# A change to a kernel

A Trainium2 kernel in raw Bass. Each change is traced through the code before it is run; then its result is given, and at the end why.

## The inputs

From the reference program:

~~~python
D_MODEL = 1024
BATCH = 1
SEQ = 512
DEPTH = 1
CHUNK = 64
N_MEM = 256
RWKV_WIDTH = D_MODEL // 2
RWKV_HEAD = 64
RWKV_HEADS = RWKV_WIDTH // RWKV_HEAD
LORA_W = 32
LORA_A = 32
LORA_G = 96
LNX_EPS = 64e-5
SWA_WIDTH = D_MODEL - RWKV_WIDTH
SWA_HEAD = 64
SWA_Q_HEADS = SWA_WIDTH // SWA_HEAD
SWA_KV_HEADS = 2
SWA_REP = SWA_Q_HEADS // SWA_KV_HEADS
WINDOW = 128
WIN_CHUNKS = WINDOW // CHUNK
WIN = WIN_CHUNKS * CHUNK
N_BUCKETS = 32
MAX_DISTANCE = 128
MEM_HEADS = 4
MEM_HEAD = D_MODEL // MEM_HEADS
N_KEYS = 128
N_EXPERTS = N_KEYS * N_KEYS
PEER_HEADS = 8
PEER_TOPK = 16
PEER_DKEY = 256
PEER_HALF = PEER_DKEY // 2
PEER_BLOCK = 128
RMS_EPS = 1e-6
NEG_INF = -1e30
RWKV_SPLITS = (RWKV_WIDTH, RWKV_WIDTH, RWKV_WIDTH, LORA_W, LORA_A, LORA_G)
RWKV_COLS = sum(RWKV_SPLITS)
SWA_Q_COLS = SWA_Q_HEADS * SWA_HEAD
SWA_KV_COLS = SWA_KV_HEADS * SWA_HEAD
SWA_COLS = SWA_Q_COLS + 2 * SWA_KV_COLS
IN_COLS = RWKV_COLS + SWA_COLS
~~~

The reference program's inputs, by name, type and shape:

~~~text
x: float32 [1, 512, 1024]
mem: float32 [1, 256, 1024]
g_mix: float32 [1, 1024]
w_in: float32 [1, 1024, 2464]
mu_shift: float32 [1, 1696]
w0: float32 [1, 512]
w_up: float32 [1, 32, 512]
a0: float32 [1, 512]
a_up: float32 [1, 32, 512]
g_up: float32 [1, 96, 512]
k_k: float32 [1, 512]
k_a: float32 [1, 512]
r_k: float32 [1, 8, 64]
lnx_w: float32 [1, 512]
lnx_b: float32 [1, 512]
sinks: float32 [1, 8]
rel_bias: float32 [32, 8]
w_out: float32 [1, 1024, 1024]
g_mem: float32 [1, 1024]
g_memkv: float32 [1, 1024]
w_mq: float32 [1, 1024, 1024]
w_mkv: float32 [1, 1024, 2048]
w_mo: float32 [1, 1024, 1024]
g_ffn: float32 [1, 1024]
w_pq: float32 [1, 1024, 2048]
sub_keys: float32 [1, 8, 2, 128, 128]
expert_u: float32 [1, 16384, 1024]
expert_v: float32 [1, 16384, 1024]
g_final: float32 [1024]
~~~

## The kernel

This version passes the check below. Parts that the changes do not touch are left out, as marked.

~~~python
from contextlib import ExitStack, contextmanager
import concourse.bass as bass
import numpy as np
from concourse import mybir
F32 = mybir.dt.float32
F32R = mybir.dt.float32r
U32 = mybir.dt.uint32
ALU = mybir.AluOpType
ACT = mybir.ActivationFunctionType
AX = mybir.AxisListType.X
P = 128
D = 1024
KD = D // P
T = 512
NT = T // P
NMEM = 256
RW = 512
NF = RW // P
HEADS = 8
HD = 64
CH = 64
NC = T // CH
LW, LA, LG = 32, 32, 96
PAD = 96
WIN = 128
KEYS = P + CH
BUCKETS = 32
MH, MHD = 4, 256
TOPK = 16
NKEYS = 128
PH = 8
RMS_EPS = 1e-6
LNX_EPS = 64e-5
NEG = -1e30
LOWEST = -3.0e38
DECAY = float(np.exp(-0.5))
SWA_SCALE = HD ** -0.5
MEM_SCALE = MHD ** -0.5
COLS = 52992
C_W0, C_A0, C_KK, C_KA, C_RK, C_LW, C_LB = (4 * i for i in range(7))
C_MU = 28
C_GMIX, C_GMEM, C_GKV = 42, 50, 58
N_PAR = 66
C_OMU, C_OKA = 66, 80
N_PARX = 84
K_ID, K_ONES, K_MASK, K_LVL, K_IOTA, K_ID64 = 0, 128, 256, 768, 1536, 1552
N_CON = 1616
SLIPS = 0, 3, 12, 13
LEVELS = 6
SLAB = 2304
NSLAB = 3
SLABS_IN = [("w_in", 256)] * 3 + [("w_in", 288)] + [("w_in", 256)] * 6
N_IN = len(SLABS_IN)
N_MK, N_MV, N_WO, N_MQ, N_MO = 4, 4, 4, 4, 4
S_MK = N_IN
S_MV = S_MK + N_MK
S_WO = S_MV + N_MV
S_MQ = S_WO + N_WO
S_MO = S_MQ + N_MQ
N_SLABS = S_MO + N_MO
class Arena:
    def __init__(self, t):
        self.t = t
    def at(self, col, *dims):
        n = int(np.prod(dims))
        v = self.t[:, col:col + n]
        if len(dims) == 2:
            v = v.rearrange("p (a b) -> p a b", b=dims[1])
        if len(dims) == 3:
            v = v.rearrange("p (a b c) -> p a b c", b=dims[1], c=dims[2])
        return v
class Memory:
    def __init__(self, nc, arena, start):
        at = Arena(arena).at
        def rounded(name, col, *dims):
            return nc.alloc_sbuf_tensor_at(name, [P, *dims], F32R, offset=start + 4 * col)[...]
        def parts(name, hi, lo):
            return tuple([rounded(f"{name}_{part}{k}", c + T * k, T) for k in range(KD)]
                         for part, c in (("hi", hi), ("lo", lo)))
# ... lines 80 to 82 left out
        self.sinks = at(col, 8)
        self.stat = at(col + 8, 84)
        col = 1792
        self.yT = at(col, KD, T)
# ... lines 87 to 90 left out
        big = NF * T
        self.ident = self.con[:, K_ID:K_ID + P]
        self.ones = self.con[:, K_ONES:K_ONES + P]
        self.mask = self.con[:, K_MASK:K_MASK + 4 * P]
# ... lines 95 to 118 left out
        def w1_alpha(q, t, i):
            lo, hi = b[3] + 256 * q + HD * i, b[10] + RW * t + HD * (4 * q + i)
            return arena[:, lo:2 * hi - lo].rearrange("p (a x) -> p a x", a=2)[:, :, 0:HD]
# ... lines 122 to 127 left out
        self.xsq = at(b[8], D)
        self.hid0 = at(b[14], D)
        self.qT = at(b[8], NF, T)
        self.kpad = at(b[15], 2, 2, T)
        self.vs = at(b[16] + KD * T + SLAB, NT, P)
        self.vT = at(b[16] + KD * T + SLAB + T, T)
        self.bias = at(b[10] + SLAB - big, HEADS, KEYS)
        self.pb = at(b[11], HEADS, 256)
        self.pt = at(b[12], 4, 4, P)
        self.kmT = at(b[0], KD, NMEM)
        self.vm = at(b[1], 2, D)
        self.memx = at(b[13], 2, D)
        self.memT = at(b[12], KD, NMEM)
        self.km0 = at(u + 2 * big, KD, NMEM)
        self.vm0 = at(u + 2 * big + 2048, 2, D)
        self.x1 = at(b[2], NT, D)
        self.mT = parts("mT", 1792, b[4])
        self.y_parts = parts("y", b[10], b[8])
        self.w_hi_mem = [rounded(f"w_hi_mem{i}", b[16] + 2048 * i, 2048) for i in range(2)]
        self.xn = at(b[8], NT, D)
        self.qmT = at(b[10], KD, T)
        self.pm = at(b[12], 4, NMEM)
        self.pmT = at(b[13], 2, T)
        self.square = at(b[12], D)
        self.oT = parts("oT", 1792, b[14])
        w = base - NSLAB * SLAB
        assert w == 1792 + KD * T
        self.htok = at(1792, NT, D)
        self.tT = at(w, KD, T)
        self.pslab = [at(b[12 + i] + 1024, KD, P) for i in range(2)]
        self.skT = at(b[6], 2 * PH, NKEYS)
        self.gf = at(b[7], D)
        self.gff = at(b[7] + D, D)
        self.x2 = self.x1
        self.ring = [at(b[i], 2 * D) for i in (0, 1, 4, 5, 8, 9, 10, 11)]
        c = b[16]
        self.qp = at(c, 2, T)
        self.sc = at(c + 1024, NT, 256)
        self.xs = at(c + 2048, D)
        self.cand = at(c + 3072, TOPK, TOPK)
        self.hot = at(c + 3072 + 256, TOPK, TOPK)
        self.cand2 = at(c + 3072 + 512, 256)
        self.s2 = at(c + 3072 + 768, P)
        c = c + 3072 + 896
# ... lines 172 to 186 left out
def signals(nc, shared, block, names):
    own = {n: nc.alloc_semaphore(name=f"{block}_{n}") for n in names.split()}
    yield shared | own
    nc.clear_and_free_semaphores(list(own.values()))
    nc.all_engine_barrier()
def chain(eng, sem):
    n = [0]
    def link(ins):
        n[0] += 1
        ins.then_inc(sem, 1)
        eng.wait_ge(sem, n[0])
    return link
def spread(v, dim, n):
    v = v.unsqueeze(dim)
    shape = list(v.shape)
    shape[dim] = n
    return v.to_broadcast(shape)
def load_slabs(sp, S, slabs, first, last):
    for n in range(first, last):
        dst, src = slabs[n]
        if n >= NSLAB:
            sp.wait_ge(*slab_used(S, n - NSLAB))
        sp.dma_start(dst, src).then_inc(S[f"slab{n % NSLAB}"], 16)
# ... lines 210 to 225 left out
def high_part(act, S, slabs, w_hi, n, base):
    whole = slabs[n][0]
    slab_landed(act, S, n)
    if n - 2 >= base:
        act.wait_ge(*slab_used(S, n - 2))
    act.activation(w_hi[n % 2][:, 0:whole.shape[1]], whole, ACT.Copy).then_inc(S["w_hi"], 1)
def low_parts(pool, S, slabs, w_hi, w_lo, first, last, base):
    for n in range(first, last):
        whole = slabs[n][0]
        pool.wait_ge(S["w_hi"], n - base + 1)
        width = whole.shape[1]
        pool.tensor_tensor(w_lo[n % NSLAB][:, 0:width], whole, w_hi[n % 2][:, 0:width].bitcast(F32),
                           ALU.subtract).then_inc(S["w_lo"], 1)
def split_matmul(pe, out, w, x, start, stop):
    pe.matmul(out, w[0], x[0], start=start, stop=False)
    pe.matmul(out, w[0], x[1], start=False, stop=False)
    return pe.matmul(out, w[1], x[0], start=False, stop=stop)
def slab_landed(pe, S, n):
    pe.wait_ge(S[f"slab{n % NSLAB}"], 16 * (n // NSLAB + 1))
def block_mix(nc, m, ps, S, dram, slabs):
    proj_act = 7
    with nc.Block() as block:
        @block.sync
        def _(sp):
# ... lines 250 to 253 left out
            load_slabs(sp, S, slabs, 0, NSLAB)
            sp.dma_start(m.bias, dram["bias"]).then_inc(S["bias"], 16)
            sp.dma_start(m.sinks, dram["sinks"].to_broadcast([P, HEADS])).then_inc(S["bias"], 16)
            sp.wait_ge(S["zeros"], 1)
            sp.dma_start(m.lora_w[0:LW, :], dram["lora"][0:LW, :]).then_inc(S["lora"], 16)
# ... lines 259 to 263 left out
        def _(pool):
# ... lines 265 to 275 left out
            pool.memset(m.pb[:, :, 0:CH], 0.0).then_inc(S["pad"], 1)
            pool.wait_ge(S["bias"], 32)
            pool.wait_ge(S["pad"], 1)
            pool.memset(m.bias[0:CH, :, WIN:KEYS], NEG).then_inc(S["pad"], 1)
            pool.wait_ge(S["pad"], 2)
            pool.memset(m.bias[CH:P, :, 0:CH], NEG).then_inc(S["pad"], 1)
            pool.wait_ge(S["pad"], 3)
            low_parts(pool, S, slabs, m.w_hi_mix, m.w_lo, 1, N_IN, 0)
# ... lines 284 to 291 left out
            def free(n):
                if n >= 2:
                    k = n - 2
                    if k < proj_act:
                        pe.wait_ge(S["proj_a"], k + 1)
                    else:
                        pe.wait_ge(S["proj_d"], k - proj_act + 1)
            def project(n, slab, w, lo):
                hi = m.w_hi_mix[slab % 2][:, 0:KD * w].rearrange("p (k c) -> p k c", k=KD)
                low = m.w_lo[slab % NSLAB][:, 0:KD * w].rearrange("p (k c) -> p k c", k=KD)
                pe.wait_ge(S["w_lo"], slab + 1)
                free(n)
                for k in range(KD):
                    if n == 0:
                        pe.wait_ge(S["hT_d"], k + 1)
                    last = split_matmul(pe, ps[:, n % 2, :], (hi[:, k, lo:lo + P], low[:, k, lo:lo + P]),
                                        (m.hT[0][k], m.hT[1][k]), k == 0, k == KD - 1)
                last.then_inc(S["proj_ps"], 1)
# ... lines 310 to 359 left out
        def _(act):
            for t in range(NT):
                act.wait_ge(S[f"x_in{t}"], 16)
                act.activation(m.xsq, m.xin[:, t, :], ACT.Square, accum_out=m.stat[:, t:t + 1]).then_inc(S["ss"], 1)
                act.wait_ge(S["ss"], t + 1)
            high = lambda n: high_part(act, S, slabs, m.w_hi_mix, n, 0)
            act.wait_ge(S["var"], 1)
            act.activation(m.stat[:, 4:8], m.stat[:, 4:8], ACT.Sqrt).then_inc(S["rstd"], 1)
            high(0)
            act.wait_ge(S["par"], 16)
            for k in range(KD):
# ... lines 371 to 373 left out
                act.activation(m.hT[0][k], ps[:, k, :], ACT.Copy,
                               scale=m.par[:, C_GMIX + k:C_GMIX + k + 1]).then_inc(S["hT_a"], 1)
            act.wait_ge(S["mem_in"], 16)
            for t in range(2):
                act.wait_ge(S["ss"], NT + t)
                act.activation(m.hid0, m.memx[:, t, :], ACT.Square, accum_out=m.stat[:, 56 + t:57 + t]).then_inc(S["ss"], 1)
            act.wait_ge(S["var"], 2)
            act.activation(m.stat[:, 58:60], m.stat[:, 58:60], ACT.Sqrt).then_inc(S["rstd"], 1)
            for n in range(proj_act):
                act.wait_ge(S["proj_ps"], n + 1)
# ... lines 384 to 395 left out
            def unshifted(n, dst, rows, c):
                act.wait_ge(S["proj_ps"], n + 1)
                act.activation(dst, ps[0:rows, n % 2, :], ACT.Copy,
                               scale=m.par[0:rows, C_OMU + c:C_OMU + c + 1]).then_inc(S["part"], 1)
            unshifted(7, m.wa[0:LW + LA, :], LW + LA, 12)
            unshifted(8, m.gd[0:LG, :], LG, 13)
# ... lines 402 to 404 left out
            for t in range(NT):
                lo = P if t == 0 else CH
                act.wait_ge(S["negm"], t + 1)
                for h in range(HEADS):
                    act.activation(m.pb[:, h, lo:256], m.pb[:, h, lo:256], ACT.Exp, bias=m.stat[:, 16 + h:17 + h],
                                   accum_out=m.stat[:, 24 + h:25 + h])
                act.activation(m.stat[:, 32:40], m.stat[:, 40:48], ACT.Exp).then_inc(S["exps"], 1)
                for i in range(3):
                    f = 3 * t + i
# ... lines 414 to 424 left out
        def _(dve):
            link = chain(dve, S["dve_mix"])
            dve.wait_ge(S["ss"], NT)
            link(dve.tensor_scalar(m.stat[:, 8:12], m.stat[:, 0:4], 1.0 / D, RMS_EPS, ALU.mult, ALU.add))
            dve.reciprocal(m.stat[:, 4:8], m.stat[:, 8:12]).then_inc(S["var"], 1)
            dve.wait_ge(S["par"], 16)
            dve.tensor_scalar(m.par[:, C_OMU:C_OMU + 14], m.par[:, C_MU:C_MU + 14], -1.0, 1.0, ALU.mult, ALU.add)
# ... lines 432 to 442 left out
            link(dve.tensor_scalar(m.stat[:, 60:62], m.stat[:, 56:58], 1.0 / D, RMS_EPS, ALU.mult, ALU.add))
            dve.reciprocal(m.stat[:, 58:60], m.stat[:, 60:62]).then_inc(S["var"], 1)
            dve.wait_ge(S["rstd"], 2)
            for t in range(2):
                dve.tensor_scalar(m.memx[:, t, :], m.memx[:, t, :], m.stat[:, 58 + t:59 + t], None, ALU.mult)
            parts = [0]
            def shift(n, dst, rows, c):
                parts[0] += 1
                dve.wait_ge(S["part"], parts[0])
                dve.scalar_tensor_tensor(dst[:, 1:T], ps[0:rows, n % 2, 0:T - 1], m.par[0:rows, C_MU + c:C_MU + c + 1],
                                         dst[:, 1:T], ALU.mult, ALU.add).then_inc(S["proj_d"], 1)
# ... lines 454 to 457 left out
            for t in range(NT):
# ... lines 459 to 469 left out
                dve.tensor_tensor(dif, m.sinks, mx, ALU.subtract)
                dve.tensor_scalar(negm, mx, -1.0, None, ALU.mult).then_inc(S["negm"], 1)
                dve.wait_ge(S["exps"], t + 1)
                link(dve.tensor_tensor(den, den, esink, ALU.add))
                link(dve.reciprocal(den, den))
# ... lines 475 to 484 left out
def block_rwkv(nc, m, ps, S, dram, slabs):
    def heads(q):
        return range(4 * q, 4 * q + 4)
    def rows(h):
        return slice(HD * (h % 2), HD * (h % 2 + 1))
    def cols(h):
        return slice(HD * h, HD * (h + 1))
    def of_chunk(c):
        return slice(CH * c, CH * (c + 1))
    def bank(q, i):
        return 3 * q + i % 3
    RB, AB, RK, AK = range(4)
# ... lines 497 to 501 left out
    def walk(unit, slip):
        for t in range(NT):
            for n, (step, level) in enumerate(steps):
                for q in range(2):
                    unit(t, q, step, level)
                if t > 0 and n in slip_at:
                    slip(t - 1, slip_at[n])
        for i in range(4):
            slip(NT - 1, i)
    with nc.Block() as block:
        @block.sync
        def _(sp):
            load_slabs(sp, S, slabs, N_IN + NSLAB, S_WO + NSLAB)
            sp.wait_ge(S["km"], KD)
            sp.dma_start(dram["km_spill"], m.km0.rearrange("p a b -> p (a b)")).then_inc(S["spill"], 16)
            sp.wait_ge(S["vm"], 2)
            sp.dma_start(dram["vm_spill"], m.vm0.rearrange("p a b -> p (a b)")).then_inc(S["spill"], 16)
        @block.tensor
        def _(pe):
# ... lines 521 to 543 left out
            def weights(n, k):
                slab_landed(pe, S, n)
                return m.slab[n % NSLAB][:, 0:2048].rearrange("p (k c) -> p k c", k=k)
            def mem_keys(n):
                w = weights(S_MK + n // 2, KD)
                if n >= 2:
                    pe.wait_ge(S["km"], n - 1)
                for k in range(KD):
                    last = pe.matmul(ps[:, 4 + n % 2, 0:NMEM], w[:, k, P * (n % 2):P * (n % 2 + 1)], m.memT[:, k, :],
                                     start=(k == 0), stop=(k == KD - 1))
                last.then_inc(S["km_ps"], 1)
# ... lines 555 to 571 left out
            for f in range(NF):
# ... lines 573 to 577 left out
                pe.matmul(ps[:, 6 + f % 2, :], m.ones, m.t1[:, f, :], start=True, stop=True).then_inc(S["bon_ps"], 1)
            pe.wait_ge(S["vm"], 2)
            for n in range(4 * NT):
                src = (m.kk, m.en, m.v, m.t1)[n // NT]
# ... lines 582 to 703 left out
        def _(act):
            act.activation(m.wa[0:LW, :], m.wa[0:LW, :], ACT.Tanh).then_inc(S["lora_in"], 1)
            act.activation(m.gd[0:LG, :], m.gd[0:LG, :], ACT.Sigmoid).then_inc(S["lora_in"], 1)
            for n in range(3 * NF):
                f, kind = n // 3, n % 3
                act.wait_ge(S["lora_ps"], n + 1)
                if kind < 2:
                    c = (C_W0, C_A0)[kind] + f
                    act.activation((m.sg, m.aa)[kind][:, f, :], ps[:, n % 4, :], ACT.Sigmoid,
                                   bias=m.par[:, c:c + 1]).then_inc(S["lora_out"], 1)
                else:
                    act.activation(m.gg[:, f, :], ps[:, n % 4, :], ACT.Copy).then_inc(S["lora_out"], 1)
# ... lines 716 to 725 left out
            def keys_out(n):
                act.wait_ge(S["km_ps"], n + 1)
                act.activation(m.km0[:, n, :], ps[:, 4 + n % 2, 0:NMEM], ACT.Copy).then_inc(S["km"], 1)
            for f in range(NF):
                act.wait_ge(S["nrm_ps"], f + 1)
# ... lines 731 to 734 left out
            act.wait_ge(S["lprev"], 1)
            act.activation(m.sg, m.sg, ACT.Exp, scale=-DECAY).then_inc(S["eprev"], 1)
            act.wait_ge(S["kk_n"], 1)
            act.activation(m.en, m.ll, ACT.Exp, scale=DECAY).then_inc(S["eneg"], 1)
            act.wait_ge(S["eneg"], 1)
            act.activation(m.ll, m.ll, ACT.Exp, scale=-DECAY).then_inc(S["epos"], 1)
            for half in range(2):
                act.wait_ge(S["vm_ps"], 2 * half + 2)
                act.activation(m.vm0[:, :, 512 * half:512 * (half + 1)], ps[:, 2 * half:2 * half + 2, :],
                               ACT.Copy).then_inc(S["vm"], 1)
            for n in range(0, 4 * NT, 2):
                act.wait_ge(S["tok_ps"], n + 1)
# ... lines 747 to 776 left out
            def slip(t, i):
                if i == 2:
                    act.wait_ge(S["oc"], t + 1)
                    act.activation(m.sq, m.ob, ACT.Square).then_inc(S["sq"], 1)
                    act.wait_ge(S["lnv"], t + 1)
                    act.activation(m.stat[:, 8:16], m.stat[:, 8:16], ACT.Sqrt).then_inc(S["lnr"], 1)
                elif i == 3:
                    act.wait_ge(S["ln_ps"], t + 1)
                    for f in range(NF):
                        last = act.activation(m.yT[:, f, P * t:P * (t + 1)], ps[:, 7, P * f:P * (f + 1)], ACT.Identity,
                                              scale=m.par[:, C_LW + f:C_LW + f + 1], bias=m.par[:, C_LB + f:C_LB + f + 1])
                    last.then_inc(S["ya"], 1)
            walk(unit, slip)
        @block.gpsimd
        def _(pool):
            pool.wait_ge(S["spill"], 32)
            def unit(t, q, step, level):
                if step == "join":
                    n = (LEVELS - 1) * t + level - 1
                    pool.wait_ge(S[f"score{q}"], 4 * (t + 1))
                    if n >= 2:
                        pool.wait_ge(S[f"y_ps{q}"], n - 1)
                    pool.tensor_tensor(m.bl[q][level % 2], m.g[q][:, :, AB, :], spread(m.lvl[level], 1, 4),
                                       ALU.mult).then_inc(S[f"bl{q}"], 1)
            walk(unit, lambda t, i: None)
        @block.vector
        def _(dve):
# ... lines 804 to 858 left out
            def unit(t, q, step, level):
                if step == "scores":
# ... lines 861 to 867 left out
                    link(dve.tensor_tensor(m.xt[q], m.g[q][:, :, AB, :], spread(m.lvl[0], 1, 4), ALU.mult))
                    dve.tensor_tensor(m.xt[q], m.xt[q], spread(m.ident, 1, 4), ALU.add).then_inc(S[f"xt{q}"], 1)
                elif step == "grow":
                    n = (LEVELS - 1) * t + level
# ... lines 872 to 892 left out
            def slip(t, i):
                mu, var, rs = m.stat[:, 0:8], m.stat[:, 16:24], m.stat[:, 8:16]
                tok = slice(P * t, P * (t + 1))
                if i < 2:
# ... lines 897 to 900 left out
                elif i == 2:
# ... lines 902 to 906 left out
                    link(last)
                    link(dve.tensor_reduce(mu, m.ob, AX, ALU.add))
                    link(dve.tensor_scalar(mu, mu, 1.0 / HD, None, ALU.mult))
                    dve.tensor_tensor(m.ob, m.ob, spread(mu, 2, HD), ALU.subtract).then_inc(S["oc"], 1)
                    dve.wait_ge(S["sq"], t + 1)
                    link(dve.tensor_reduce(var, m.sq, AX, ALU.add))
                    link(dve.tensor_scalar(var, var, 1.0 / HD, LNX_EPS, ALU.mult, ALU.add))
                    dve.reciprocal(rs, var).then_inc(S["lnv"], 1)
# ... lines 915 to 922 left out
def block_memory(nc, m, ps, S, dram, slabs):
    ss, rstd = m.stat[:, 0:8], m.stat[:, 8:16]
    def column(v, k, c):
        return m.par[:, c + k:c + k + 1]
    with nc.Block() as block:
        @block.sync
        def _(sp):
            sp.dma_start(m.x1, dram["x"].rearrange("(t p) d -> p t d", p=P)).then_inc(S["x1_in"], 16)
            load_slabs(sp, S, slabs, S_WO + NSLAB, S_MQ + NSLAB)
            sp.wait_ge(S["spill"], 32)
            sp.dma_start(m.kmT.rearrange("p a b -> p (a b)"), dram["km_spill"]).then_inc(S["km_in"], 16)
            sp.dma_start(m.vm.rearrange("p a b -> p (a b)"), dram["vm_spill"]).then_inc(S["km_in"], 16)
            sp.dma_start(m.gff, dram["g_ffn"].to_broadcast([P, D])).then_inc(S["peer_in"], 16)
            sp.dma_start(m.skT, dram["sub_keys"]).then_inc(S["peer_in"], 16)
            sp.dma_start(m.gf, dram["g_final"].to_broadcast([P, D])).then_inc(S["peer_in"], 16)
            load_slabs(sp, S, slabs, S_MQ + NSLAB, N_SLABS)
            for p in range(2):
                sp.dma_start(m.pslab[p], dram["w_pq"][:, 1024 * p:1024 * (p + 1)]).then_inc(S[f"pq_in{p}"], 16)
        @block.tensor
        def _(pe):
            def weights(n, k):
                pe.wait_ge(S["w_lo"], n - S_WO)
                return [v[:, 0:2048].rearrange("p (k c) -> p k c", k=k)
                        for v in (m.w_hi_mem[n % 2], m.w_lo[n % NSLAB])]
            def rows_product(first, count, src, banks, sem):
                for n in range(count):
                    half, ks = n // 2, n % 2
                    whole = first + n == S_WO
                    if whole:
                        slab_landed(pe, S, S_WO)
                        w = m.slab[S_WO % NSLAB][:, 0:2048].rearrange("p (k c) -> p k c", k=4)
                    else:
                        w = weights(first + n, 4)
                        if first + n == S_WO + 1:
                            pe.wait_ge(S["y_lo"], KD)
                    for t in range(NT):
                        for k in range(4):
                            o = ps[:, banks[half] + t, :]
                            start, stop = ks == 0 and k == 0, ks == 1 and k == 3
                            tok = slice(P * t, P * (t + 1))
                            if whole:
                                last = pe.matmul(o, m.yT[:, 4 * ks + k, tok], w[:, k, :], start=start, stop=stop)
                            else:
                                last = split_matmul(pe, o, [v[4 * ks + k][:, tok] for v in src],
                                                    [v[:, k, :] for v in w], start, stop)
                        if first + n == N_SLABS - 1:
                            last.then_inc(S["x2_ps"], 1)
                    if first + n < N_SLABS - 1:
                        last.then_inc(S[sem], 1)
            rows_product(S_WO, N_WO, m.y_parts, (4, 0), "wo_ps")
            pe.wait_ge(S["x1"], 2 * NT)
            pe.wait_ge(S["xn2"], NT)
            for k in range(KD):
                for t in range(NT):
                    last = pe.transpose(ps[:, k, P * t:P * (t + 1)], m.xn[:, t, P * k:P * (k + 1)], m.ident)
                last.then_inc(S["mT_ps"], 1)
            pe.wait_ge(S["mT_d"], KD)
            for n in range(KD):
                w = weights(S_MQ + n // 2, KD)
                if n >= 2:
                    pe.wait_ge(S["qm"], n - 1)
                for k in range(KD):
                    last = split_matmul(pe, ps[:, 4 + n % 2, :], [v[:, k, P * (n % 2):P * (n % 2 + 1)] for v in w],
                                        [v[k] for v in m.mT], k == 0, k == KD - 1)
                last.then_inc(S["mq_ps"], 1)
            pe.wait_ge(S["qm"], KD)
            pe.wait_ge(S["km_in"], 32)
            def scores(h):
                for t in range(NT):
                    if h > 0:
                        pe.wait_ge(S["mexp"], NT * (h - 1) + t + 1)
                    for k in range(2):
                        last = pe.matmul(ps[:, t, 0:NMEM], m.qmT[:, 2 * h + k, P * t:P * (t + 1)], m.kmT[:, 2 * h + k, :],
                                         start=(k == 0), stop=(k == 1))
                    last.then_inc(S["ml_ps"], 1)
            scores(0)
            for h in range(MH):
                if h > 0:
                    pe.wait_ge(S["pmT"], h)
                for t in range(NT):
                    pe.wait_ge(S["pm"], NT * h + t + 1)
                    for c in range(2):
                        last = pe.transpose(ps[:, 4 + c, P * t:P * (t + 1)], m.pm[:, t, P * c:P * (c + 1)], m.ident)
                last.then_inc(S["pmT_ps"], 1)
                if h + 1 < MH:
                    scores(h + 1)
                pe.wait_ge(S["pmT"], h + 1)
                if h > 0:
                    pe.wait_ge(S["oT"], h)
                for e in range(2):
                    for c in range(2):
                        last = pe.matmul(ps[:, 6 + e, :], m.vm[:, c, MHD * h + P * e:MHD * h + P * (e + 1)], m.pmT[:, c, :],
                                         start=(c == 0), stop=(c == 1))
                last.then_inc(S["oT_ps"], 1)
            pe.wait_ge(S["oT"], MH)
            rows_product(S_MO, N_MO, m.oT, (0, 4), "mo_ps")
            for t in range(NT):
                pe.wait_ge(S["htok"], t + 1)
                for k in range(KD):
                    last = pe.transpose(ps[:, 2 * t + k // 4, P * (k % 4):P * (k % 4 + 1)],
                                        m.htok[:, t, P * k:P * (k + 1)], m.ident)
                last.then_inc(S["tT_ps"], 1)
        @block.gpsimd
        def _(pool):
            low_parts(pool, S, slabs, m.w_hi_mem, m.w_lo, S_WO + 1, N_SLABS, S_WO + 1)
        @block.scalar
        def _(act):
            for k in range(KD):
                act.activation(m.y_parts[0][k], m.yT[:, k, :], ACT.Copy).then_inc(S["y_hi"], 1)
            high = lambda n: high_part(act, S, slabs, m.w_hi_mem, n, S_WO + 1)
            for n in range(S_WO + 1, S_MQ + 2):
                high(n)
            for t in range(NT):
                act.wait_ge(S["x1"], NT + t + 1)
                act.activation(m.xn[:, t, :], m.x1[:, t, :], ACT.Square, accum_out=ss[:, t:t + 1]).then_inc(S["ss2"], 1)
            act.wait_ge(S["var2"], 1)
            act.activation(rstd[:, 0:4], rstd[:, 0:4], ACT.Sqrt).then_inc(S["rstd2"], 1)
            for k in range(KD):
                act.wait_ge(S["mT_ps"], k + 1)
                act.activation(m.mT[0][k], ps[:, k, :], ACT.Copy, scale=column(m, k, C_GMEM)).then_inc(S["mT_a"], 1)
            for n in range(KD):
                act.wait_ge(S["mq_ps"], n + 1)
                act.activation(m.qmT[:, n, :], ps[:, 4 + n % 2, :], ACT.Copy).then_inc(S["qm"], 1)
                if n % 2 == 1:
                    high(S_MQ + 2 + n // 2)
            for h in range(MH):
                for t in range(NT):
                    n = NT * h + t
                    act.wait_ge(S["mmax"], n + 1)
                    if h > 0:
                        act.wait_ge(S["pmT_ps"], h)
                    act.activation(m.pm[:, t, :], ps[:, t, 0:NMEM], ACT.Exp, bias=m.stat[:, 16 + n:17 + n],
                                   scale=MEM_SCALE, accum_out=m.stat[:, 32 + n:33 + n]).then_inc(S["mexp"], 1)
                act.wait_ge(S["pmT_ps"], h + 1)
                act.activation(m.pmT, ps[:, 4:6, :], ACT.Copy).then_inc(S["pmT"], 1)
            high(S_MO + 2)
            high(S_MO + 3)
            def turned(t):
                act.wait_ge(S["tT_ps"], t + 1)
                act.activation(m.tT[:, 0:4, P * t:P * (t + 1)], ps[:, 2 * t, :].rearrange("p (k q) -> p k q", k=4),
                               ACT.Copy).then_inc(S["tT_a"], 1)
            for t in range(NT):
                act.wait_ge(S["x2"], NT + t + 1)
                act.activation(m.square, m.x1[:, t, :], ACT.Square, accum_out=ss[:, t:t + 1]).then_inc(S["ss2"], 1)
                act.wait_ge(S["ss2"], NT + t + 1)
                act.wait_ge(S["var2"], 2 + t)
                act.activation(rstd[:, t:t + 1], rstd[:, t:t + 1], ACT.Sqrt).then_inc(S["rstd2"], 1)
                if t > 1:
                    turned(t - 2)
            turned(NT - 2)
            turned(NT - 1)
        @block.vector
        def _(dve):
            link = chain(dve, S["dve_mem"])
            def inverse(n):
                link(dve.tensor_scalar(rstd[:, 0:n], ss[:, 0:n], 1.0 / D, RMS_EPS, ALU.mult, ALU.add))
                dve.reciprocal(rstd[:, 0:n], rstd[:, 0:n]).then_inc(S["var2"], 1)
            def residual(half, t, bank, done):
                v = m.x1[:, t, 512 * half:512 * (half + 1)]
                dve.tensor_tensor(v, v, ps[:, bank + t, :], ALU.add).then_inc(done, 1)
            for k in range(KD):
                dve.wait_ge(S["y_hi"], k + 1)
                dve.tensor_tensor(m.y_parts[1][k], m.yT[:, k, :], m.y_parts[0][k].bitcast(F32),
                                  ALU.subtract).then_inc(S["y_lo"], 1)
            dve.wait_ge(S["x1_in"], 16)
            for half in range(2):
                dve.wait_ge(S["wo_ps"], 2 * half + 2)
                for t in range(NT):
                    residual(half, t, (4, 0)[half], S["x1"])
            dve.wait_ge(S["ss2"], NT)
            inverse(4)
            dve.wait_ge(S["rstd2"], 1)
            for t in range(NT):
                dve.tensor_scalar(m.xn[:, t, :], m.x1[:, t, :], rstd[:, t:t + 1], None, ALU.mult).then_inc(S["xn2"], 1)
            for k in range(KD):
                dve.wait_ge(S["mT_a"], k + 1)
                dve.scalar_tensor_tensor(m.mT[1][k], ps[:, k, :], column(m, k, C_GMEM),
                                         m.mT[0][k].bitcast(F32), ALU.mult, ALU.subtract).then_inc(S["mT_d"], 1)
            def maxima(h):
                for t in range(NT):
                    n = NT * h + t
                    dve.wait_ge(S["ml_ps"], n + 1)
                    link(dve.tensor_reduce(m.stat[:, 16 + n:17 + n], ps[:, t, 0:NMEM], AX, ALU.max))
                    dve.tensor_scalar(m.stat[:, 16 + n:17 + n], m.stat[:, 16 + n:17 + n], -MEM_SCALE, None,
                                      ALU.mult).then_inc(S["mmax"], 1)
            maxima(0)
            for h in range(MH):
                for t in range(NT):
                    n = NT * h + t
                    dve.wait_ge(S["mexp"], n + 1)
                    link(dve.reciprocal(m.stat[:, 32 + n:33 + n], m.stat[:, 32 + n:33 + n]))
                    dve.tensor_scalar(m.pm[:, t, :], m.pm[:, t, :], m.stat[:, 32 + n:33 + n], None,
                                      ALU.mult).then_inc(S["pm"], 1)
                if h + 1 < MH:
                    maxima(h + 1)
                dve.wait_ge(S["oT_ps"], h + 1)
                if h == 0:
                    dve.wait_ge(S["qm"], KD)
                for e in range(2):
                    last = dve.tensor_copy(m.oT[0][2 * h + e], ps[:, 6 + e, :])
                link(last)
                for e in range(2):
                    last = dve.tensor_tensor(m.oT[1][2 * h + e], ps[:, 6 + e, :], m.oT[0][2 * h + e].bitcast(F32),
                                             ALU.subtract)
                last.then_inc(S["oT"], 1)
            dve.wait_ge(S["x1"], 2 * NT)
            dve.wait_ge(S["mo_ps"], 2)
            for t in range(NT):
                residual(0, t, 0, S["x2"])
            dve.wait_ge(S["peer_in"], 48)
            def normed(t):
                dve.wait_ge(S["ss2"], NT + t + 1)
                link(dve.tensor_scalar(rstd[:, t:t + 1], ss[:, t:t + 1], 1.0 / D, RMS_EPS, ALU.mult, ALU.add))
                dve.reciprocal(rstd[:, t:t + 1], rstd[:, t:t + 1]).then_inc(S["var2"], 1)
                dve.wait_ge(S["rstd2"], 2 + t)
                if t == 2:
                    dve.wait_ge(S["x2_ps"], NT)
                dve.scalar_tensor_tensor(m.htok[:, t, :], m.x1[:, t, :], rstd[:, t:t + 1], m.gff, ALU.mult,
                                         ALU.mult).then_inc(S["htok"], 1)
            def turned(t):
                dve.wait_ge(S["tT_ps"], t + 1)
                dve.tensor_copy(m.tT[:, 4:8, P * t:P * (t + 1)],
                                ps[:, 2 * t + 1, :].rearrange("p (k q) -> p k q", k=4)).then_inc(S["tT_d"], 1)
            for t in range(NT):
                dve.wait_ge(S["x2_ps"], t + 1)
                residual(1, t, 4, S["x2"])
                if t > 0:
# ... lines 1150 to 1155 left out
CHOICE_AT = (1, 2, 5, 6)
GATES_AT = 5
AHEAD = 2
def chosen(h, t, more):
    if t + AHEAD < NT:
        return h, t + AHEAD
    return (h + 1, t + AHEAD - NT) if more else None
def block_peer(nc, m, ps, S, dram, out):
    ss, rstd = m.stat[:, 0:4], m.stat[:, 4:8]
    slots = len(m.ring)
    per_head = NT * TOPK
    credits = slots
    with nc.Block() as block:
        @block.sync
        def _(sp):
            with sp.Fori(1, PH) as h:
                for p in range(2):
                    col = sp.snap(2048 * h + 1024 * p)
                    sp.wait_ge(S["q_ps"], 2 * h + p - 1)
                    sp.dma_start(m.pslab[p], dram["w_pq"][:, bass.ds(col, 1024)]).then_inc(S[f"pq_in{p}"], 16)
            for t in range(NT):
                sp.wait_ge(S["final"], t + 1)
                sp.dma_start(out[P * t:P * (t + 1), :], m.x2[:, t, :]).then_inc(S["stored"], 16)
            sp.wait_ge(S["stored"], 16 * NT)
        @block.gpsimd
        def _(pool):
            pool.memset(m.small[:, 32:34], 0.0).then_inc(S["pool_in"], 1)
            pool.wait_ge(S["pool_in"], 1)
            with pool.Fori(0, PH) as h:
                for t in range(NT):
                    for k in range(TOPK):
                        if k == 0:
                            pool.wait_ge(S["idx"], NT * h + t + 1)
                        if k % 2 == 0:
                            pool.wait_ge(S["pool_in"], per_head // 2 * h + TOPK // 2 * t + k // 2 + 1)
                            pool.wait_ge(S["slot_free"], per_head * h + TOPK * t + k + 2)
                            pool.tensor_tensor(m.small[:, 34:35], m.small[:, 32:33], m.small[:, 33:34],
                                               ALU.add).then_inc(S["pool_in"], 1)
                        pool.indirect_dma_start(m.ring[k % slots], None, dram["experts"], bass.IndirectOffsetOnAxis(
                            ap=m.idx[:, t, k:k + 1], axis=0)).then_inc(S[f"ring{k % slots}"], 16)
        @block.tensor
        def _(pe):
            def query(head, p, ks):
                for k in ks:
                    if k == 0:
                        pe.wait_ge(S[f"pq_in{p}"], 16 * head + 16)
                        if not isinstance(head, int) or head > 0:
                            pe.wait_ge(S["q"], 2 * head)
                    last = pe.matmul(ps[:, 4 + p, :], m.pslab[p][:, k, :], m.tT[:, k, :], start=(k == 0),
                                     stop=(k == KD - 1))
                if k == KD - 1:
                    last.then_inc(S["q_ps"], 1)
            def key_scores(head, tiles=range(NT)):
                for t in tiles:
                    for p in range(2):
                        c = 256 * (t % 2) + P * p
                        last = pe.matmul(ps[:, 6 + t // 2, c:c + P], m.qp[:, p, P * t:P * (t + 1)],
                                         m.skT[:, 2 * head + p, :] if isinstance(head, int) else
                                         m.skT[:, bass.ds(2 * head + p, 1), :].rearrange("p a b -> p (a b)"),
                                         start=True, stop=True)
                return last
# ... lines 1217 to 1250 left out
        def _(act):
            def query(head, p):
                act.wait_ge(S["q_ps"], 2 * head + p + 1)
                if not isinstance(head, int) or head > 0:
                    act.wait_ge(S["sc_ps"], head)
                act.activation(m.qp[:, p, :], ps[:, 4 + p, :], ACT.Copy).then_inc(S["q"], 1)
            def key_scores(head):
                act.wait_ge(S["sc_ps"], head + 1)
                if not isinstance(head, int) or head > 0:
                    act.wait_ge(S["idx"], NT * head)
                act.activation(m.sc.rearrange("p (a t) b -> p a (t b)", a=2), ps[:, 6:8, :],
                               ACT.Copy).then_inc(S["sc"], 1)
            def gates(head, t):
                act.wait_ge(S["top"], NT * head + t + 1)
                act.activation(m.gate[:, t, :], m.cv, ACT.Exp, bias=m.small[:, 0:1],
                               accum_out=m.small[:, 1:2]).then_inc(S["gexp"], 1)
            for p in range(2):
                act.wait_ge(S["q0_ps"], p + 1)
# ... lines 1269 to 1280 left out
            def body(h, more):
                for t in range(NT):
                    for g in range(TOPK // 2):
# ... lines 1284 to 1288 left out
                        for k in (2 * g, 2 * g + 1):
                            act.wait_ge(S["slot_free"], per_head * h + TOPK * t + k + 1 + credits - 4)
                            act.activation(m.diag[:, k % 4, :], m.ident, ACT.Copy,
                                           scale=m.hid[:, TOPK * t + k:TOPK * t + k + 1]).then_inc(S["diag"], 1)
                        if more and t == 0 and g in (3, 6):
                            query(h + 1, g // 6)
# ... lines 1295 to 1301 left out
            for t in range(NT):
                act.wait_ge(S["x3"], t + 1)
                act.activation(m.xs, m.x2[:, t, :], ACT.Square, accum_out=ss[:, t:t + 1]).then_inc(S["ss3"], 1)
                act.wait_ge(S["ss3"], t + 1)
                act.wait_ge(S["var3"], 1 + t)
                act.activation(rstd[:, t:t + 1], rstd[:, t:t + 1], ACT.Sqrt).then_inc(S["rstd3"], 1)
        @block.vector
        def _(dve):
# ... lines 1310 to 1312 left out
            def settle(ins):
                dve.drain()
            def choose(head, t, piece):
                def top16(val, ind, src, rest):
                    settle(dve.max(val[:, 0:8], src))
                    dve.max_index(ind[:, 0:8], val[:, 0:8], src)
                    settle(dve.match_replace(rest, val[:, 0:8], src, LOWEST))
                    settle(dve.max(val[:, 8:16], rest))
                    settle(dve.max_index(ind[:, 8:16], val[:, 8:16], rest))
# ... lines 1322 to 1334 left out
                top16(m.cv, m.ci, m.cand.rearrange("p a b -> p (a b)"), m.cand2)
                dve.tensor_scalar(m.small[:, 0:1], m.cv[:, 0:1], -1.0, None, ALU.mult).then_inc(S["top"], 1)
            def place(head, t):
                settle(dve.tensor_scalar(m.ch[:, 0, :], m.ci, 4, None, ALU.logical_shift_right))
                settle(dve.tensor_scalar(m.ch[:, 1, :], m.ci, 15, None, ALU.bitwise_and))
                for a in range(2):
                    settle(dve.tensor_tensor(m.hot, spread(m.ch[:, a, :], 2, TOPK), spread(m.iota, 1, TOPK), ALU.is_equal))
                    settle(dve.tensor_tensor(m.hot, m.hot, spread(m.ti[:, a, :], 1, TOPK), ALU.mult))
                    settle(dve.tensor_reduce(m.i12[:, a, :], m.hot, AX, ALU.add))
                dve.scalar_tensor_tensor(m.idx[:, t, :], m.i12[:, 0, :], float(NKEYS), m.i12[:, 1, :], ALU.mult,
                                         ALU.add).then_inc(S["idx"], 1)
                dve.wait_ge(S["gexp"], NT * head + t + 1)
                settle(dve.reciprocal(m.small[:, 2:3], m.small[:, 1:2]))
                settle(dve.tensor_scalar(m.gate[:, t, :], m.gate[:, t, :], m.small[:, 2:3], None, ALU.mult))
# ... lines 1349 to 1351 left out
            def add(h, t):
                dve.wait_ge(S["slot_free"], per_head * h + TOPK * (t + 1) + credits)
                dve.tensor_tensor(m.x2[:, t, :], m.x2[:, t, :],
                                  ps[:, 2 * (t % 2):2 * (t % 2) + 2, :].rearrange("p a b -> p (a b)"),
                                  ALU.add).then_inc(S["acc_free"], 1)
# ... lines 1357 to 1388 left out
MIX_SIGNALS = (
    "w_hi w_lo vs_ps vs zeros mem_in x_in0 x_in1 x_in2 x_in3 con par par2 bias pad ss var rstd xn hT_ps hT_a hT_d proj_ps proj_a proj_d part lg_ps "
    "lg_free negm exps probs pt_ps pt pv_ps pv dve_mix")
RWKV_SIGNALS = (
# ... lines 1393 to 1396 left out
MEMORY_SIGNALS = (
    "x2_ps htok tT_ps tT_a tT_d w_hi w_lo y_hi y_lo wo_ps mq_ps mo_ps x1_in km_in x1 xn2 mT_ps mT_a mT_d qm mexp ml_ps "
    "pm pmT_ps pmT oT oT_ps ss2 var2 rstd2 mmax x2 dve_mem")
PEER_SIGNALS = (
    "q0_ps q0 sc0_ps sc0 q_ps q final stored pool_in idx slot_free sc_ps sc acc_free diag ss3 "
    "var3 rstd3 top gexp dot gelu hid x3 choose dve_peer " + " ".join(f"ring{i}" for i in range(8)))
def program(nc, dram, out, debug=None):
    with ExitStack() as ctx:
        arena = ctx.enter_context(nc.sbuf_tensor("arena", [P, COLS], F32))
        start = nc.sbuf_base - 4 * COLS
        ps = ctx.enter_context(nc.psum_tensor("ps", [P, 8, 512], F32))
        m = Memory(nc, arena, start)
        shared = {n: ctx.enter_context(nc.semaphore(n)) for n in ("slab0", "slab1", "slab2", "lora", "spill", "peer_in", "pq_in0",
                                                                   "pq_in1")}
        slabs = []
        at = 0
# ... lines 1413 to 1430 left out
def t5_buckets():
    import math
    rel = np.arange(KEYS)[None, :] - CH - np.arange(P)[:, None]
    half, exact = BUCKETS // 2, BUCKETS // 4
    n = np.abs(rel)
    nf = np.maximum(n, 1).astype(np.float32)
    large = exact + (np.log(nf / np.float32(exact)) / np.float32(math.log(128 / exact))
                     * np.float32(half - exact)).astype(np.int32)
    large = np.minimum(large, half - 1)
    return np.where(rel > 0, half, 0) + np.where(n < exact, n, large)
# ... lines 1441 to 1454 left out
def by_columns(w, width):
    f = w.shape[1]
    return w.reshape(KD, P, f // width, width).transpose(1, 2, 0, 3).reshape(P, -1)
def by_rows(w, halves):
    return w.reshape(2, 4, P, halves, 512).transpose(2, 3, 0, 1, 4).reshape(P, -1)
# ... lines 1460 to 1488 left out
def spills(nc):
    return {n: nc.dram_tensor(n, (P, 2 * D), F32, kind="Internal").ap() for n in ("km_spill", "vm_spill")}
def kernel(**inputs):
    import concourse.bacc as bacc
    from concourse.bass_utils import run_bass_kernel_spmd
    nc = bacc.Bacc("TRN2", target_bir_lowering=False, num_devices=1)
    arrays = lay_out(inputs)
    dram = {n: nc.dram_tensor(n, a.shape, mybir.dt.from_np(a.dtype), kind="ExternalInput").ap()
            for n, a in arrays.items()}
    out = nc.dram_tensor("out", (T, D), F32, kind="ExternalOutput").ap()
    dram |= spills(nc)
    program(nc, dram, out)
    r = run_bass_kernel_spmd(nc, [arrays], core_ids=[0])
    return r.results[0]["out"].reshape(1, T, D)
~~~

## The check

Each version is built for the chip and then run in the instruction-level simulator with its race detector on. The run must end, and the outputs must be finite and agree with the reference within bounds. A version can fail by a data race, a semaphore race, a deadlock, NaN or inf, wrong values, a read of memory that it has not written, or a refusal by the build. The simulator fills memory that was never written with NaN and refuses most reads of bytes that still belong to an earlier tile.

## Change 1, to the kernel above

~~~diff
--- before.py
+++ after.py
@@ -146,8 +146,8 @@
         self.w_hi_mem = [rounded(f"w_hi_mem{i}", b[16] + 2048 * i, 2048) for i in range(2)]
         self.xn = at(b[8], NT, D)
         self.qmT = at(b[10], KD, T)
-        self.pm = at(b[12], 4, NMEM)
-        self.pmT = at(b[13], 2, T)
+        self.pm = [at(b[8] + 1024 * i, NT, NMEM) for i in range(2)]
+        self.pmT = [at(b[13], 2, T), at(b[9], 2, T)]
         self.square = at(b[12], D)
         self.oT = parts("oT", 1792, b[14])
         w = base - NSLAB * SLAB
@@ -989,31 +989,40 @@
             pe.wait_ge(S["km_in"], 32)
             def scores(h):
                 for t in range(NT):
-                    if h > 0:
-                        pe.wait_ge(S["mexp"], NT * (h - 1) + t + 1)
+                    if h > 1:
+                        pe.wait_ge(S["mexp"], NT * (h - 1))
                     for k in range(2):
-                        last = pe.matmul(ps[:, t, 0:NMEM], m.qmT[:, 2 * h + k, P * t:P * (t + 1)], m.kmT[:, 2 * h + k, :],
+                        last = pe.matmul(ps[:, 2 * (h % 2) + t // 2, NMEM * (t % 2):NMEM * (t % 2 + 1)],
+                                         m.qmT[:, 2 * h + k, P * t:P * (t + 1)], m.kmT[:, 2 * h + k, :],
                                          start=(k == 0), stop=(k == 1))
-                    last.then_inc(S["ml_ps"], 1)
-            scores(0)
-            for h in range(MH):
+                    if t % 2 == 1:
+                        last.then_inc(S["ml_ps"], 1)
+            def turn(h):
                 if h > 0:
                     pe.wait_ge(S["pmT"], h)
                 for t in range(NT):
                     pe.wait_ge(S["pm"], NT * h + t + 1)
                     for c in range(2):
-                        last = pe.transpose(ps[:, 4 + c, P * t:P * (t + 1)], m.pm[:, t, P * c:P * (c + 1)], m.ident)
+                        last = pe.transpose(ps[:, 4 + c, P * t:P * (t + 1)], m.pm[h % 2][:, t, P * c:P * (c + 1)], m.ident)
                 last.then_inc(S["pmT_ps"], 1)
-                if h + 1 < MH:
-                    scores(h + 1)
+            def outputs(h):
                 pe.wait_ge(S["pmT"], h + 1)
                 if h > 0:
                     pe.wait_ge(S["oT"], h)
                 for e in range(2):
                     for c in range(2):
-                        last = pe.matmul(ps[:, 6 + e, :], m.vm[:, c, MHD * h + P * e:MHD * h + P * (e + 1)], m.pmT[:, c, :],
-                                         start=(c == 0), stop=(c == 1))
+                        last = pe.matmul(ps[:, 6 + e, :], m.vm[:, c, MHD * h + P * e:MHD * h + P * (e + 1)],
+                                         m.pmT[h % 2][:, c, :], start=(c == 0), stop=(c == 1))
                 last.then_inc(S["oT_ps"], 1)
+            scores(0)
+            scores(1)
+            for h in range(MH + 1):
+                if h < MH:
+                    turn(h)
+                if h + 2 < MH:
+                    scores(h + 2)
+                if h > 0:
+                    outputs(h - 1)
             pe.wait_ge(S["oT"], MH)
             rows_product(S_MO, N_MO, m.oT, (0, 4), "mo_ps")
             for t in range(NT):
@@ -1045,16 +1054,24 @@
                 act.activation(m.qmT[:, n, :], ps[:, 4 + n % 2, :], ACT.Copy).then_inc(S["qm"], 1)
                 if n % 2 == 1:
                     high(S_MQ + 2 + n // 2)
-            for h in range(MH):
+            def exps(h):
+                if h > 1:
+                    act.wait_ge(S["pmT_ps"], h - 1)
                 for t in range(NT):
                     n = NT * h + t
                     act.wait_ge(S["mmax"], n + 1)
-                    if h > 0:
-                        act.wait_ge(S["pmT_ps"], h)
-                    act.activation(m.pm[:, t, :], ps[:, t, 0:NMEM], ACT.Exp, bias=m.stat[:, 16 + n:17 + n],
-                                   scale=MEM_SCALE, accum_out=m.stat[:, 32 + n:33 + n]).then_inc(S["mexp"], 1)
+                    act.activation(m.pm[h % 2][:, t, :], ps[:, 2 * (h % 2) + t // 2, NMEM * (t % 2):NMEM * (t % 2 + 1)],
+                                   ACT.Exp, bias=m.stat[:, 16 + n:17 + n], scale=MEM_SCALE,
+                                   accum_out=m.stat[:, 32 + n:33 + n]).then_inc(S["mexp"], 1)
+            exps(0)
+            exps(1)
+            for h in range(MH):
                 act.wait_ge(S["pmT_ps"], h + 1)
-                act.activation(m.pmT, ps[:, 4:6, :], ACT.Copy).then_inc(S["pmT"], 1)
+                if h > 1:
+                    act.wait_ge(S["oT_ps"], h - 1)
+                act.activation(m.pmT[h % 2], ps[:, 4:6, :], ACT.Copy).then_inc(S["pmT"], 1)
+                if h + 2 < MH:
+                    exps(h + 2)
             high(S_MO + 2)
             high(S_MO + 3)
             def turned(t):
@@ -1101,23 +1118,20 @@
             def maxima(h):
                 for t in range(NT):
                     n = NT * h + t
-                    dve.wait_ge(S["ml_ps"], n + 1)
-                    link(dve.tensor_reduce(m.stat[:, 16 + n:17 + n], ps[:, t, 0:NMEM], AX, ALU.max))
+                    dve.wait_ge(S["ml_ps"], 2 * h + t // 2 + 1)
+                    link(dve.tensor_reduce(m.stat[:, 16 + n:17 + n],
+                                           ps[:, 2 * (h % 2) + t // 2, NMEM * (t % 2):NMEM * (t % 2 + 1)], AX, ALU.max))
                     dve.tensor_scalar(m.stat[:, 16 + n:17 + n], m.stat[:, 16 + n:17 + n], -MEM_SCALE, None,
                                       ALU.mult).then_inc(S["mmax"], 1)
-            maxima(0)
-            for h in range(MH):
+            def probabilities(h):
                 for t in range(NT):
                     n = NT * h + t
                     dve.wait_ge(S["mexp"], n + 1)
                     link(dve.reciprocal(m.stat[:, 32 + n:33 + n], m.stat[:, 32 + n:33 + n]))
-                    dve.tensor_scalar(m.pm[:, t, :], m.pm[:, t, :], m.stat[:, 32 + n:33 + n], None,
+                    dve.tensor_scalar(m.pm[h % 2][:, t, :], m.pm[h % 2][:, t, :], m.stat[:, 32 + n:33 + n], None,
                                       ALU.mult).then_inc(S["pm"], 1)
-                if h + 1 < MH:
-                    maxima(h + 1)
+            def outputs(h):
                 dve.wait_ge(S["oT_ps"], h + 1)
-                if h == 0:
-                    dve.wait_ge(S["qm"], KD)
                 for e in range(2):
                     last = dve.tensor_copy(m.oT[0][2 * h + e], ps[:, 6 + e, :])
                 link(last)
@@ -1125,6 +1139,17 @@
                     last = dve.tensor_tensor(m.oT[1][2 * h + e], ps[:, 6 + e, :], m.oT[0][2 * h + e].bitcast(F32),
                                              ALU.subtract)
                 last.then_inc(S["oT"], 1)
+            maxima(0)
+            maxima(1)
+            probabilities(0)
+            dve.wait_ge(S["qm"], KD)
+            for h in range(MH + 1):
+                if h + 2 < MH:
+                    maxima(h + 2)
+                if h + 1 < MH:
+                    probabilities(h + 1)
+                if h > 0:
+                    outputs(h - 1)
             dve.wait_ge(S["x1"], 2 * NT)
             dve.wait_ge(S["mo_ps"], 2)
             for t in range(NT):
~~~

### Trace

1. The hunks in order.
- `__init__`: `m.pm` becomes two buffers at `b[8]` and `b[8]+1024`, 1024 columns each. `m.pmT` becomes two, at `b[13]` and `b[9]`.
- PE `scores`: two tiles per bank, bank `2*(h%2)+t//2`, columns `256*(t%2)`. `ml_ps` counts pairs, and the wait is on `mexp` for h>1.
- PE `turn`/`outputs`: banks 4,5 and 6,7, reordered so that outputs trail by one head.
- ACT `exps`: waits on `pmT_ps` once per head. The `pmT` copy gains a wait on `oT_ps`.
- DVE `maxima`, `probabilities`, `outputs`: new indices and order. The wait on `qm` moves before the loop.

2. SBUF place of `pm`. It covers columns `b[8]` to `b[8]+2047`. `xn` was `at(b[8], NT, D)`, 4096 columns, so both `pm` buffers lie inside its range. Could the first Exp overwrite `xn` while PE still transposes it? Exp 0 waits `mmax` ≥ 1, which follows `ml_ps` ≥ 1. PE issues that matmul after all `mT_ps` transposes, and the Trainium skill's TensorE page says matmuls complete in program order. The low `y` parts at the same place were read before those transposes. This closes.

3. Place of `pmT[1]`. The spacing of `b` is in a left-out part of `__init__`. The ring list names `b[8]`, `b[9]`, `b[10]`, `b[11]` as separate 2048-column slots, so `pm` (2048 columns) stops before `b[9]` and `pmT[1]` (1024) before `b[10]`, where `qmT` begins, if the list is ascending. The bytes at `b[9]` last held `xn` or low `y`, both dead by step 2. Loads during attention go to `b[0]`, `b[1]`, `b[6]`, `b[7]`, the slabs, `b[12]+1024` and `b[13]+1024`. None meets the new ranges. `w_lo` is placed in left-out lines, but it is live together with `xn`, which already covered this area.

4. PSUM before `scores(0)` and `scores(1)`. These write banks 0,1 and 2,3 with no `mexp` wait. Who read them last? ACT and DVE read `ps[:, k, :]` for mT, and PE waited `mT_d` ≥ 8. Each DVE read there followed ACT's `mT_a`. Banks 4,5 come free with `qm` ≥ 8.

5. Two tiles in one bank. Tile 0 runs k=0 start and k=1 stop in columns 0:256. Tile 1 then starts in 256:512. The second start clears written bits over the bank, not data, and tile 0's sum is finished. All values survive. No open group is broken.

6. `ml_ps` counts. Head 0 gives 1 after t=1 and 2 after t=3; head 1 gives 3,4; head 3 ends at 8. DVE waits `2*h + t//2 + 1`: n=0,1 need 1, n=2,3 need 2, n=9 needs 5, n=15 needs 8. So DVE reads a bank only once PE has filled both halves, and a PE write never meets that DVE read.

7. Bank reuse. `scores(2)` writes banks 0,1 after `mexp` ≥ 4, so all four Exps of head 0 are complete, each after its own maximum. `scores(3)` needs `mexp` ≥ 8, which covers head 1 in banks 2,3. Reads and rewrites are ordered.

8. Do DVE and ACT now read one bank together? After n=0, `mmax` becomes 1 and ACT reads bank 0, columns 0:256. DVE goes straight to n=1, whose `ml_ps` ≥ 1 already holds, and reduces bank 0, columns 256:512. Nothing orders the pair. Before the change each tile had its own bank and Exp t followed maximum t. The Trainium skill's PSUM page says that even a ScalarE read with a VectorE read of one bank × quadrant raises a collision on the chip. Neither access writes, so there is no ordinary memory conflict, and no value changes through ordering. Whether the simulator's detector counts two reads as a bank conflict is not shown by any printed line. This stays open as the main risk.

9. `pm` reuse. `exps(2)` waits `pmT_ps` ≥ 1, meaning `turn(0)` finished reading `pm[0]`; `turn(0)` had itself waited `pm` ≥ 4, covering DVE's scaling. `exps(3)` waits 2 for `pm[1]`. Heads 0 and 1 write fresh buffers. Inside `turn`, `pm` counts 4h+t+1 match `probabilities`, whose `mexp` wait n+1 precedes each in-place scale. The reciprocal is linked before it is used as a scalar.

10. `pmT` reuse and banks 4,5. `turn(h)` waits `pmT` ≥ h, so ACT has copied head h-1 out. The copy for h=2 waits `oT_ps` ≥ 1: `outputs(0)` has read `pmT[0]`. The copy for h=3 waits 2. PE `outputs(h)` waits `pmT` ≥ h+1 for its input and `oT` ≥ h for banks 6,7.

11. Cycle test.
- PE: s0 s1 t0 s2 t1 s3 o0 t2 o1 t3 o2 o3.
- ACT: e0 e1 c0 e2 c1 e3 c2 c3.
- DVE: m0 m1 p0 m2 p1 m3 p2 o0 p3 o1 o2 o3.

t0 needs p0, which needs e0. m2 needs s2, which follows t0 and needs only e0. p1 is next and feeds t1, which also needs c0; c0 needs only t0. m3 needs s3, after t1. p2 needs e2, whose maxima m2 are done. DVE o0 needs PE o0, which needs c0. t2 needs c1 and p2. c2 needs t2 and PE o0. p3 needs e3, which follows c1 and m3. t3 needs c2 and p3; c3 needs t3 and PE o1; PE o3 needs c3 and DVE o2. Every edge points backwards, so no deadlock.

12. Moved `qm` wait. `oT[0]` starts at 1792 over the high mT parts. `dve.wait_ge(S["qm"], KD)` still stands before the first `outputs`, and `qm` 8 implies PE is through with mT.

13. Tail. `rows_product(S_MO, ...)` writes banks 0–3 after `oT` ≥ 4; all Exps completed through `pm` 16. Banks 4–7 are free by `pmT` 4 and `oT` 4. `high(S_MO + 2)` keeps its place after the last copy. `m.square` at `b[12]` no longer shares bytes with `pm`. Statistics columns 16+n and 32+n remain one per tile.

14. Operands. PE reads `pm` and `pmT` from SBUF, a score matmul's output stays within 256 columns of one bank, and VectorE reads one PSUM tensor. The list indexing by `h % 2` is applied at every printed use. Semaphores have one incrementing engine each.

15. Weighing. No printed wait is missing for a write, and no count is off. The riskiest new accesses are the `pm` writes over `xn`, closed by `act.wait_ge(S["mmax"], n + 1)`. The unordered read pair of step 8 breaks the chip's bank rule but touches disjoint columns and writes nothing. If the detector flags reads against reads, the fault is a bank conflict at head 0; otherwise the version should end with right values. The forecast leans to a pass, with B as the alternative.

Verdict before the run: it passes the check (chance of passing: 66 in 100).

### Result

The version failed with a data race.

~~~text
PsumBankConflict: PSUM bank conflict (core 0): Activation READ(ps) and the earlier DVE READ(ps) both use PSUM bank 0, partitions 0-31, and nothing orders them: the earlier instruction is DVE instruction #363 and engine Activation is only synchronized with DVE instructions through #362.
Prior Instruction I-5037 : DVE TensorReduce wait:S[memory_ml_ps]>=1 out=[dt.float32@arena_set+1725:[[52992, 128], [1, 1]]] in=[dt.float32@ps_set+256:[[4096, 128], [1, 256]]] op=AluOpType.max axis=AxisListType.X  update:S[memory_dve_mem]++1
Current Instruction I-4901 : ACT Activation wait:S[memory_mmax]>=1 out=[dt.float32@arena_set+29184:[[52992, 128], [1, 256]], dt.float32@arena_set+1740:[[52992, 128], [1, 1]]] in=[dt.float32@ps_set:[[4096, 128], [1, 256]], dt.float32@arena_set+1724:[[52992, 128], [1, 1]], 0.0625, 0] func=ActivationFunctionType.Exp  update:S[memory_mexp]++1
~~~

## Trying a fix

Step 8 found it: ACT's Exp of tile 0 waits only `memory_mmax`>=1, so nothing orders it behind DVE's TensorReduce #363 of tile 1, columns 256 on, in bank 0. Each Exp must wait for both maxima of its bank: 2, 2, 4, 4, and so on.

~~~diff
--- before.py
+++ after.py
@@ -1060,5 +1060,5 @@
                 for t in range(NT):
                     n = NT * h + t
-                    act.wait_ge(S["mmax"], n + 1)
+                    act.wait_ge(S["mmax"], n - t % 2 + 2)
                     act.activation(m.pm[h % 2][:, t, :], ps[:, 2 * (h % 2) + t // 2, NMEM * (t % 2):NMEM * (t % 2 + 1)],
                                    ACT.Exp, bias=m.stat[:, 16 + n:17 + n], scale=MEM_SCALE,
~~~

With n = NT*h + t, the count is even and covers both reductions of the bank; the second `mmax` increment follows its linked reduction. All of `maxima(h)` stands before any DVE wait on the Exps of head h, and the highest count is 16, so no deadlock arises. PE refills a bank only after all four Exps of the head. What remains is a second fault behind the first, such as the left-out spacing of `b` or an unseen conflict, which seems unlikely. Chance of passing: 88 in 100.

The patched version passed the check.

The run confirms that raising the Exp's wait orders the unordered pair of reads, with no second fault showing; the patched version was not run on a chip. The patch cures the fault in every head, since `exps(h)` serves all four. It gives up one overlap: the Exp of an even tile no longer runs beside the maximum of the odd tile in its bank. Both buffers and the packed scores stay, and no other printed place needs mending.

## Why change 1 failed

The deciding rule is in the Trainium skill's PSUM page: two engines may not access one bank and quadrant at once, reads against reads included, whether or not they touch the same columns.

Formerly each tile had its own bank, `ps[:, t, 0:NMEM]`, which kept Exp t apart from maximum t+1.

A chip is exposed to harm too. The page reports error 1004 and mostly wrong data for overlapping ACT and DVE reads. This kernel was not run on a chip, but both reads are released almost together, so overlap is likely.

The trace in hindsight. Step 8 named the exact pair and cited the rule, then left it open: "Whether the simulator's detector counts two reads as a bank conflict is not shown". Step 15 turned that doubt into a pass. The rule includes reads against reads, and the check runs with its race detector on, so the unordered pair was reason enough to forecast a failure.

Step 8 also says "no value changes through ordering", and step 15 excuses the pair because it "touches disjoint columns and writes nothing". Both are false comfort: the PSUM page reports wrong data for colliding readers and the error at disjoint columns as well.

Step 6 is true for PE against DVE; the pair that fails is DVE against ACT. The counts of step 6 and the queue orders of step 11 hold on recount, and the patched version passed with both unchanged.

To carry over. When a change packs tiles that had separate PSUM banks into one bank, check every pair of engines that can touch that bank in the same 32-partition quadrant, reads included. A wait for only the tile's own count, on a semaphore counted per tile, does not keep one engine's read of the next tile apart from another engine's read of the previous one.
